# Macaron transformer block: half FFN, stick-breaking attention, half FFN

A Trainium2 kernel in Tile, and a series of changes to it. Each change is traced through the code, then its result is given.

The kernel runs a feed-forward half step, a stick-breaking attention step and a second feed-forward half step on 1024 tokens, which the host reverses in time. Each fp32 matmul operand is split into a high and a low F32R part (an ACT copy, then a DVE or Pool subtraction), and most products are three matmuls into one PSUM bank. Most feed-forward products use a seven-product block scheme whose hidden operands pass through DRAM `keep` tiles. Attention runs over 8 head pairs; a list `plan` of timed steps (`scores`, `turn`, `apply`, `qkv` fills, weight loads) is sorted and traced in that order. Dependencies are recorded from the traced order of accesses, and a tile that reuses a slot waits for the release of the tile before it.

## The inputs

The reference program's inputs, by name, type and shape:

~~~text
x: float32 [1, 1024, 1024]
l0_ff1_norm: float32 [1024]
l0_ff1_w_in: float32 [1024, 5632]
l0_ff1_w_out: float32 [2816, 1024]
l0_mix_norm: float32 [1024]
l0_sb_w_qkv: float32 [1024, 3072]
l0_sb_q_norm: float32 [64]
l0_sb_k_norm: float32 [64]
l0_sb_w_o: float32 [1024, 1024]
l0_ff2_norm: float32 [1024]
l0_ff2_w_in: float32 [1024, 5632]
l0_ff2_w_out: float32 [2816, 1024]
l1_ff1_norm: float32 [1024]
l1_ff1_w_in: float32 [1024, 5632]
l1_ff1_w_out: float32 [2816, 1024]
l1_mix_norm: float32 [1024]
l1_lru_w_in: float32 [1024, 2048]
l1_lru_conv_w: float32 [4, 1024]
l1_lru_conv_b: float32 [1024]
l1_lru_w_r: float32 [16, 64, 64]
l1_lru_b_r: float32 [1024]
l1_lru_w_i: float32 [16, 64, 64]
l1_lru_b_i: float32 [1024]
l1_lru_lambda: float32 [1024]
l1_lru_w_o: float32 [1024, 1024]
l1_ff2_norm: float32 [1024]
l1_ff2_w_in: float32 [1024, 5632]
l1_ff2_w_out: float32 [2816, 1024]
~~~

## The kernel

This version passes the check below.

~~~python
from contextlib import ExitStack, contextmanager
from functools import partial
import concourse.bass as bass
import concourse.tile as tile
from concourse import mybir
from concourse._compat import with_exitstack
from concourse.masks import make_identity
F32 = mybir.dt.float32
F32R = mybir.dt.float32r
I32 = mybir.dt.int32
AF = mybir.ActivationFunctionType
ALU = mybir.AluOpType
AX = mybir.AxisListType
PSUM = bass.MemoryType.PSUM
P = 128
T = 1024
D = 1024
F = 2816
H = 16
DH = 64
NT = T // P
KD = D // P
NJ = F // P
NP = H // 2
EPS = 1e-6
NHALF = 512
ORDER = (4, 5, 6, 7, 0, 1, 2, 3)
BANKS = {"bz": 3, "bq": 2, "bt": 2, "bo": 1, "ka": 2, "kc": 2, "kb": 4, "ma": 4, "mb": 4}
ON_POOL = {"wo0", "wo1", "wo2", "wo3", "xl0", "xl2", "xl3", "xl4"}
PARTS = {"a": 9.0, "b": 14.0, "c": 21.0, "d": 17.0}
PAIR = sum(PARTS.values())
UNITS = {"a": (1, 1), "b": (0, 0), "c": (1, 0), "d": (0, 1)}
BEFORE = {"a": (0, 1), "b": (1, 1), "c": (0, 0), "d": (1, 0)}
FILLS = {"a": 3, "b": 6, "c": 8, "d": 7}
LOADS = (("a", 6.0), ("b", 8.0), ("d", 2.0), ("d", 8.0))
SHARES = (("b", 6.0), ("b", 11.0), ("c", 3.0), ("c", 9.0), ("c", 15.0), ("d", 1.5), ("d", 5.0), ("d", 8.5))
TURN, APPLY = 4.0, 2.3
RAW = 6
RH = 4
H_TILES = 8
U_TILES = 18
PLACES = (9, 10, 11, 12, 8, 13, 14, 15, 4, 5, 6, 7, 3, 0, 2, 1)
IN_TURN = ("ka", "kc", "kb", "ma", "mb")
CHUNK = 256
NQ = NJ // 2
CHUNKS = ((0, 1), (2, 3), (4, 5), (6, 7), (8, 9), (10,))
SEVEN = (
    (5, "ma", True, (((0, 0), -1), ((0, 1), 1))),
    (1, "mb", True, (((0, 0), 1), ((1, 1), 1))),
    (4, "ma", True, (((1, 0), 1),)),
    (3, "mb", True, (((0, 1), 1), ((1, 1), 1))),
    (7, "ma", False, (((0, 0), 1),)),
    (2, "mb", True, (((1, 0), 1), ((1, 1), -1))),
    (6, "ma", True, (((1, 1), 1),)),
)
EARLY_CHUNKS = 3
BY_BLOCK = 3
SOON = 40
ON_POOL_H = {2: (1,), 6: (1, 3, 5)}
W_OF = {
    1: ((0, 0), (1, 1), "add"), 2: ((0, 0),), 3: ((0, 1), (1, 1), "subtract"), 4: ((1, 0), (0, 0), "subtract"),
    5: ((1, 1),), 6: ((0, 0), (0, 1), "add"), 7: ((1, 0), (1, 1), "add"),
}
H_OF = {
    1: ((0, 0), (1, 1), "add"), 2: ((0, 1), (1, 1), "add"), 3: ((0, 0),), 4: ((1, 1),), 5: ((0, 0), (1, 0), "add"),
    6: ((0, 1), (0, 0), "subtract"), 7: ((1, 0), (1, 1), "subtract"),
}
SHARE = 7
EARLY = ("bq",)
ROUND = ("bq", "bt", "bq", "bt", "bo")
@with_exitstack
def macaron_kernel(ctx, tc, x, g1, w1_in, w1_out, gm, w_qkv, gq, gk, w_o, g2, w2_in, w2_out, out):
    nc = tc.nc
    act, dve, pool_e, pe, sp = nc.scalar, nc.vector, nc.gpsimd, nc.tensor, nc.sync
    cpool = ctx.enter_context(tc.tile_pool(name="cpool", bufs=1))
    dram = ctx.enter_context(tc.tile_pool(name="dram", bufs=1, space=bass.MemoryType.DRAM))
    turn = [0]
    place = {"u": 0, "rp": 0, "raw": 0, "rh": 0, "h": 0}
    def lane(name):
        return pool_e if name in ON_POOL else dve
    @contextmanager
    def pools(*names, side=None):
        with ExitStack() as s:
            yield {n: s.enter_context(tc.tile_pool(name=n, bufs=2, side=side, reuse_waits="tile")) for n in names}
    psum = []
    @contextmanager
    def banks(name):
        with tc.tile_pool(name=name, bufs=1, space=PSUM, reuse_waits="tile") as p:
            psum.append((p, {}))
            yield
            psum.pop()
    @contextmanager
    def as_at(mark):
        now = tc.cur_priority
        tc.cur_priority = mark
        yield
        tc.cur_priority = now
    @contextmanager
    def sooner(n):
        n = min(n, tc.cur_priority)
        tc.cur_priority -= n
        yield
        tc.cur_priority += n
    def bank(tag):
        p, used = psum[-1]
        if tag not in IN_TURN:
            return p.tile([P, NHALF], F32, name=tag, bufs=BANKS[tag])
        i = used[tag] = (used.get(tag, -1) + 1) % BANKS[tag]
        return p.tile([P, NHALF], F32, name=f"{tag}{i}", bufs=1)
    def any_bank(tags=ROUND):
        turn[0] += 1
        return bank(tags[turn[0] % len(tags)])
    below = cpool.tile([P, 16], F32, name="below")
    ident = cpool.tile([P, P], F32, name="ident")
    make_identity(nc, ident)
    xh = cpool.tile([P, KD, T], F32R, name="xh")
    xl = cpool.tile([P, KD, T], F32R, name="xl")
    above = cpool.tile([P, 112], F32, name="above")
    pool_e.memset(below, 0.0)
    pool_e.memset(above, 0.0)
    x_keep = [dram.tile([T, D], F32, name=f"x_keep{i}") for i in range(2)]
    o_keep = dram.tile([NP * P, T], F32, name="o_keep")
    def split(raw, hi, lo, engine=None):
        act.activation(hi, raw, AF.Copy)
        (engine or dve).tensor_tensor(lo, raw, hi.bitcast(F32), op=ALU.subtract)
    def rsqrt(pool, ss, inv_n, y=None):
        shape = list(ss.shape)
        a, u = (pool.tile(shape, F32, name=f"rs_{n}", bufs=2 if y is None else 1) for n in "au")
        if y is None:
            y = pool.tile(shape, F32, name="rs_y")
            dve.tensor_scalar(a, ss, inv_n, EPS, op0=ALU.mult, op1=ALU.add)
        else:
            act.activation(a, ss, AF.Copy, scale=inv_n, bias=EPS)
        dve.tensor_scalar(y.bitcast(I32), a.bitcast(I32), -0.5, -550020641.0, op0=ALU.mult, op1=ALU.add)
        for _ in range(3):
            dve.scalar_tensor_tensor(out=u, in0=y, scalar=0.5, in1=a, op0=ALU.mult, op1=ALU.mult)
            dve.tensor_tensor(u, u, y, op=ALU.mult)
            dve.scalar_tensor_tensor(out=y, in0=u, scalar=1.5, in1=y, op0=ALU.subtract, op1=ALU.mult)
        return y
    def load_gain(pl, g):
        t = pl["xs"].tile([P, D], F32, name="gain", bufs=1)
        sp.dma_start(t, g.broadcast_to([P, D]))
        return t
    HALVES = [slice(c * NHALF, (c + 1) * NHALF) for c in range(2)]
    def rows(tb):
        return slice(tb * P, (tb + 1) * P)
    def squares(pl, row, tbs, ss, halves=(0, 1)):
        for i, tb in enumerate(tbs):
            for h in halves:
                junk = pl["hs"].tile([P, NHALF], F32, name="hs", bufs=1)
                act.activation(junk, row(tb, h), AF.Square, accum_out=ss[:, i, h : h + 1])
    def norm(pl, row, tbs, gain, ss=None):
        n = len(tbs)
        if ss is None:
            ss = pl["xs"].tile([P, n, 2], F32, name="ss")
            squares(pl, row, tbs, ss)
        st = pl["xs"].tile([P, n], F32, name="st")
        dve.tensor_tensor(st, ss[:, :, 0], ss[:, :, 1], op=ALU.add)
        r = rsqrt(pl["xs"], st, 1.0 / D)
        turns = []
        for i, tb in enumerate(tbs):
            xs = pl["xs"].tile([P, D], F32, name="xs")
            for h in range(2):
                dve.scalar_tensor_tensor(
                    out=xs[:, HALVES[h]], in0=row(tb, h), scalar=r[:, i : i + 1], in1=gain[:, HALVES[h]],
                    op0=ALU.mult, op1=ALU.mult,
                )
            turns.append(partial(turned, xs, tb))
        return turns
    def turned(xs, tb, bk, tl=None):
        for d in range(2):
            tp = bank(bk)
            for k in range(4):
                pe.transpose(tp[:, k * P : (k + 1) * P], xs[:, (4 * d + k) * P : (4 * d + k + 1) * P], ident)
            dst = (slice(None), slice(4 * d, 4 * d + 4), slice(tb * P, (tb + 1) * P))
            tp = tp.rearrange("p (k c) -> p k c", c=P)
            split(tp, xh[dst], xl[dst])
            if tl is None:
                continue
            q = (slice(None), slice(None), slice(tb % 4 * P, (tb % 4 + 1) * P))
            t1, t2, t3, t4 = (t[q] for t in tl)
            if tb >= 4:
                act.activation(t4 if d else t1, tp, AF.Copy)
            elif d == 0:
                act.activation(t3, tp, AF.Copy)
                dve.tensor_tensor(t1, tp, t1, op=ALU.subtract)
            else:
                dve.tensor_tensor(t3, tp, t3, op=ALU.subtract)
                dve.tensor_tensor(t2, tp, t1, op=ALU.subtract)
                pool_e.tensor_tensor(t4, t4, t2, op=ALU.subtract)
    def mm3(dst, pairs, start=True, stop=True, onto=False):
        n = len(pairs)
        for i, ((ah, al), (bh, bl)) in enumerate(pairs):
            pe.matmul(dst, ah, bh, start=start and i == 0, stop=False, skip_group_check=onto)
            pe.matmul(dst, ah, bl, start=False, stop=False, skip_group_check=onto)
            pe.matmul(dst, al, bh, start=False, stop=stop and i == n - 1, skip_group_check=onto)
    def mixed(pl):
        return [pl[f"tl{i}"].tile([P, 4, NHALF], F32, name=f"tl{i}", bufs=1) for i in range(4)]
    def in_turn(pl, name, n, shape, dt):
        i = place[name] % n
        place[name] += 1
        return pl[f"{name}{i}"].tile(shape, dt, name=name, bufs=1)
    def raw_tile(pl):
        return in_turn(pl, "raw", RAW, [P, D], F32)
    def stream(pl, w_in, q, part):
        c0 = part * F + q * 2 * P
        halves = []
        for d in range(2):
            raw = raw_tile(pl).rearrange("p (k c) -> p k c", k=4)
            sp.dma_start(
                raw, w_in[d * NHALF : (d + 1) * NHALF, c0 : c0 + 2 * P].rearrange("(k p) c -> p k c", p=P)
            )
            halves.append(raw)
        return halves
    def columns(raw, j):
        return raw[:, :, j * P : (j + 1) * P]
    def operand_raw(pl, w_out, keep, m, c):
        qs = CHUNKS[c]
        n = len(qs)
        w_q = w_out.rearrange("(q j p) c -> p q j c", j=2, p=P)
        parts = []
        for j, h in W_OF[m][:2]:
            parts.append(raw_tile(pl).rearrange("p (q c) -> p q c", q=2)[:, :n])
            sp.dma_start(parts[-1], w_q[:, qs[0] : qs[0] + n, j, HALVES[h]])
        h = in_turn(pl, "rh", RH, [P, D], F32) if "rh0" in pl else raw_tile(pl)
        parts.append(h.rearrange("p (q c) -> p q c", q=2)[:, :n])
        sp.dma_start(parts[-1], keep[m][c])
        return parts
    def u_tile(pl):
        return in_turn(pl, "u", U_TILES, [P, 4, P], F32R)
    def small(pl, name):
        if name == "h":
            return in_turn(pl, "h", H_TILES, [P, NHALF], F32)
        return pl[name].tile([P, NHALF], F32, name=name, bufs={"s": 5, "sf": 4, "g": 5}[name])
    def unit(pl, src, engine):
        hi, lo = u_tile(pl), u_tile(pl)
        split(src, hi, lo, engine)
        return hi, lo
    T0, T1 = HALVES[1], HALVES[0]
    def first_pair(pl, raws, turns):
        place["u"] = place["h"] = 0
        us = {
            (j, part): [unit(pl, columns(raws[part][d], j), pool_e) for d in range(2)]
            for j in range(2)
            for part in range(2)
        }
        turns = list(turns)
        hb = {}
        for t, c in ((0, T0), (1, T1)):
            ps = {key: bank("ka" if key[1] == 0 else "kc") for key in us}
            for c0 in range(0, NHALF, CHUNK):
                cc = slice(c.start + c0, c.start + c0 + CHUNK)
                for key, w in us.items():
                    if key == (1, 1) and turns:
                        turns.pop(0)()
                    mm3(
                        ps[key][:, c0 : c0 + CHUNK],
                        [
                            ((w[k // 4][0][:, k % 4], w[k // 4][1][:, k % 4]), (xh[:, k, cc], xl[:, k, cc]))
                            for k in range(KD)
                        ],
                    )
            for j in range(2):
                h = small(pl, "h")
                g = pl[f"h{place['h'] + 3}"].tile([P, NHALF], F32, name="h", bufs=1)
                act.activation(g, ps[j, 0], AF.Silu)
                dve.tensor_tensor(h, ps[j, 1], g, op=ALU.mult)
                hb[j, t] = h
        return hb
    def ffn_in(pl, w_in, keep, tl, hb, right, last):
        def put(q, hb):
            c = next(i for i, qs in enumerate(CHUNKS) if q in qs)
            for m in (3, 4, 1, 2, 6, 5, 7):
                of = H_OF[m]
                src = hb[of[0]]
                if len(of) == 3:
                    src = small(pl, "h")
                    dve.tensor_tensor(src, hb[of[0]], hb[of[1]], op=getattr(ALU, of[2]))
                sp.dma_start(keep[m][c][:, q - CHUNKS[c][0], :], src)
        parts = []
        for i in (0, 1, 3):
            hi, lo = (pl[f"t{i}{n}"].tile([P, 4, NHALF], F32R, name=f"t{i}{n}", bufs=1) for n in "hl")
            for k in (slice(0, 2), slice(2, 4)):
                split(tl[i][:, k], hi[:, k], lo[:, k])
            parts.append([(hi[:, k], lo[:, k]) for k in range(4)])
        split(tl[2], xh[:, 0:4, T1], xl[:, 0:4, T1])
        right.close()
        def quarter(d, c):
            return [(xh[:, 4 * d + k, c], xl[:, 4 * d + k, c]) for k in range(4)]
        b11, b21, b22 = quarter(0, T0), quarter(1, T0), quarter(1, T1)
        t1, t2, t4 = parts
        t3 = quarter(0, T1)
        def prepare(raw):
            a11, a12, a21, a22 = (columns(raw[d], j) for j in range(2) for d in range(2))
            f = {}
            us = {}
            def mix(n, x, y, op):
                f[n] = small(pl, "sf").rearrange("p (k c) -> p k c", c=P)
                dve.tensor_tensor(f[n], x, y, op=op)
            us["a11"] = unit(pl, a11, pool_e)
            mix("s1", a21, a22, ALU.add)
            us["s1"] = unit(pl, f["s1"], pool_e)
            mix("s2", f["s1"], a11, ALU.subtract)
            us["a12"] = unit(pl, a12, pool_e)
            us["s2"] = unit(pl, f["s2"], pool_e)
            mix("s4", a12, f["s2"], ALU.subtract)
            us["s4"] = unit(pl, f["s4"], pool_e)
            mix("s3", a11, a21, ALU.subtract)
            us["s3"] = unit(pl, f["s3"], pool_e)
            us["a22"] = unit(pl, a22, pool_e)
            return us
        def product(b, w, xs, fresh):
            mm3(b, [((w[0][:, k], w[1][:, k]), xs[k]) for k in range(4)], start=fresh, onto=not fresh)
        def seven(us, result):
            def copy(b):
                s = small(pl, "s")
                act.activation(s, b, AF.Copy)
                return s
            def out(j, t, b, s):
                dve.tensor_tensor(result(j, t), b, s, op=ALU.add)
            a, c = bank("ka"), bank("kc")
            product(a, us["a11"], b11, True)
            s1 = copy(a)
            product(c, us["s1"], t1, True)
            s5 = copy(c)
            b = bank("kb")
            product(b, us["a12"], b21, True)
            out(0, 0, b, s1)
            product(a, us["s2"], t2, False)
            s2 = copy(a)
            product(c, us["s4"], b22, False)
            out(0, 1, c, s2)
            product(a, us["s3"], t3, False)
            s3 = copy(a)
            out(1, 1, a, s5)
            b = bank("kb")
            product(b, us["a22"], t4, True)
            out(1, 0, b, s3)
        more = ExitStack()
        pl = pl | more.enter_context(pools("sf", "s", "g", side="right"))
        before = hb
        for q in range(1, NQ):
            gs, hb = {}, {}
            def gate(j, t):
                gs[j, t] = small(pl, "g")
                return gs[j, t]
            def up(j, t):
                hb[j, t] = small(pl, "h")
                return hb[j, t]
            with sooner(SOON if q == 1 else 0):
                us = prepare(stream(pl, w_in, q, 0))
            seven(us, gate)
            if q == 1:
                put(0, before)
            for g in gs.values():
                act.activation(g, g, AF.Silu)
            us = prepare(stream(pl, w_in, q, 1))
            if q == NQ - 1:
                last()
            seven(us, up)
            for k, h in hb.items():
                pool_e.tensor_tensor(h, h, gs[k], op=ALU.mult)
            put(q, hb)
        more.close()
    def ffn_out(pl, w_out, keep, x_from, ahead, at):
        place["rp"] = 0
        x_sb = [pl[f"x{h}"].tile([P, NT, NHALF], F32, name=f"x{h}", bufs=1) for h in range(2)]
        def room(n):
            i = PLACES[place["rp"] % len(PLACES)]
            place["rp"] += 1
            return pl[f"rp{i}"].tile([P, 2, NHALF], F32R, name="rp", bufs=1)[:, :n]
        def operands(m, c):
            n = len(CHUNKS[c])
            *w, h = ahead.pop((m, c), None) or operand_raw(pl, w_out, keep, m, c)
            if len(w) == 2:
                dve.tensor_tensor(w[0], w[0], w[1], op=getattr(ALU, W_OF[m][2]))
            wh, wl, hh, hl = (room(n) for _ in range(4))
            split(w[0], wh, wl, pool_e)
            split(h, hh, hl, pool_e if c in ON_POOL_H.get(m, ()) else dve)
            return (wh, wl), (hh, hl)
        def load(th, h):
            for tb in range(4 * (1 - th), 4 * (1 - th) + 4):
                sp.dma_start(x_sb[h][:, tb, :], x_from[rows(tb), HALVES[h]])
        open_banks = {}
        loaded = set()
        for m, tag, fresh, goes in SEVEN:
            last = m == SEVEN[-1][0]
            if fresh:
                open_banks[tag] = [bank(tag) for _ in range(4)]
            bs = open_banks[tag]
            ops = [operands(m, c) for c in range(len(CHUNKS))]
            for (th, h), _ in goes:
                if (th, h) not in loaded:
                    load(th, h)
                    loaded.add((th, h))
            def add(ts, cs):
                for c in cs:
                    (wh, wl), (hh, hl) = ops[c]
                    for i, q in enumerate(CHUNKS[c]):
                        for t in ts:
                            s = slice(t * P, (t + 1) * P)
                            mm3(
                                bs[t], [((hh[:, i, s], hl[:, i, s]), (wh[:, i], wl[:, i]))],
                                fresh and q == 0, q == NQ - 1, not fresh,
                            )
            n = len(CHUNKS) - BY_BLOCK if last else len(CHUNKS)
            for c in range(n):
                add(range(4), [c])
                at(x_sb, m, c)
            for t in range(4):
                add([t], range(n, len(CHUNKS)))
                for (th, h), sign in goes:
                    xc = x_sb[h][:, 4 * (1 - th) + t, :]
                    dve.scalar_tensor_tensor(
                        out=xc, in0=bs[t], scalar=0.5 * sign, in1=xc, op0=ALU.mult, op1=ALU.add
                    )
                if last:
                    at(x_sb, m, f"block {t}")
            at(x_sb, m, "end")
    def keeps(name):
        return {
            m: [dram.tile([P, len(qs), NHALF], F32, name=f"{name}_{m}_{c}") for c, qs in enumerate(CHUNKS)]
            for m in range(1, 8)
        }
    STREAM = (
        *(f"u{i}" for i in range(8, 16)), *(f"h{i}" for i in range(H_TILES)), *(f"u{i}" for i in range(8)),
        *(f"u{i}" for i in range(16, U_TILES)),
    )
    SECOND = (*(f"rh{i}" for i in range(RH)), *(f"rp{i}" for i in range(len(PLACES))), "x0", "x1")
    RAWS = [f"raw{i}" for i in range(RAW)]
    MIXED = [f"tl{i}" for i in (0, 1, 3, 2)]
    SPLIT = [f"t{i}{n}" for i in (0, 1, 3) for n in "hl"]
    def early(pl, w_out, keep, ahead):
        for c in range(EARLY_CHUNKS):
            m = SEVEN[0][0]
            ahead[m, c] = operand_raw(pl, w_out, keep, m, c)
    keep = keeps("k1")
    pending = []
    with pools(*RAWS) as pr:
        ops = {}
        right = ExitStack()
        tl = mixed(right.enter_context(pools(*MIXED, side="right")))
        with banks("ps1"), pools(*STREAM) as pa:
            with pools("x") as px, pools("xs", "hs", side="right") as pl:
                rows_of = {}
                def load_x(tbs):
                    for tb in tbs:
                        rows_of[tb] = px["x"].tile([P, D], F32, name="x", bufs=NT)
                        sp.dma_start(rows_of[tb], x[rows(tb), :])
                def normed(tbs):
                    pending.extend(norm(pl, lambda tb, h: rows_of[tb][:, HALVES[h]], tbs, gain))
                def turn_rows(tbs):
                    while pending:
                        pending.pop(0)("kb", tl)
                    if tbs:
                        normed(tbs)
                load_x(ORDER[:2])
                gain = load_gain(pl, g1)
                ahead = [stream(pr, w1_in, 0, 0)]
                load_x(ORDER[2:4])
                ahead.append(stream(pr, w1_in, 0, 1))
                load_x(ORDER[4:])
                normed(ORDER[:2])
                turn_rows(ORDER[2:4])
                hb = first_pair(
                    pa | pr, ahead, [lambda i=i: turn_rows(ORDER[i : i + 2]) for i in (4, 6, 8)]
                )
            with pools(*SPLIT) as pt:
                ffn_in(pa | pr | pt, w1_in, keep, tl, hb, right, lambda: early(pr, w1_out, keep, ops))
        norms = ExitStack()
        pn = norms.enter_context(pools("xs", "hs", side="right"))
        with banks("ps2"), pools(*SECOND) as pl:
            gain_m = load_gain(pn, gm)
            half = pn["xs"].tile([P, 4, 2], F32, name="half", bufs=1)
            def at(x_sb, m, where):
                def row(tb, h):
                    return x_sb[h][:, tb, :]
                def store(tbs, hs):
                    for tb in tbs:
                        for h in hs:
                            sp.dma_start(x_keep[0][rows(tb), HALVES[h]], row(tb, h))
                def turn_rows(bk, n):
                    for _ in range(n):
                        pending.pop(0)(bk)
                if (m, where) == (7, "end"):
                    pending.extend(norm(pn, row, (4, 5), gain_m))
                    store((4, 5, 6, 7), (0, 1))
                elif (m, where) == (2, 3):
                    turn_rows("ma", 2)
                elif (m, where) == (2, "end"):
                    squares(pn, row, range(4), half, (0,))
                    pending.extend(norm(pn, row, (6, 7), gain_m))
                    store(range(4), (0,))
                elif m == 6 and str(where).startswith("block"):
                    t = int(where[-1])
                    turn_rows("mb", (2, 0, 1, 1)[t])
                    squares(pn, row, (t,), half[:, t : t + 1], (1,))
                    pending.extend(norm(pn, row, (t,), gain_m, half[:, t : t + 1]))
                    store((t,), (1,))
            ffn_out(pl | pr, w1_out, keep, x, ops, at)
    on_banks = ExitStack()
    on_banks.enter_context(banks("psa"))
    marks = []
    with ExitStack() as stack:
        pl = dict(stack.enter_context(pools(
            "raw_qkv", "wq1", "wq0", "wq2", "wq3", "vst0", "qk1", "qk0", "vst1", "st1", "st0", "sq",
        )))
        g_sb = []
        for nm, src in (("gq", gq), ("gk", gk)):
            t = cpool.tile([P, 1], F32, name=nm + "_sb")
            sp.dma_start(t, src)
            g_sb.append(t)
        def weights_of(p, state):
            wh, wl = state["wq"] = {}, {}
            def step(k):
                if k % 4 == 0:
                    wq = pl[f"wq{(2 * p + k // 4) % 4}"]
                    state["h"], state["l"] = (wq.tile([P, 4, 3 * P], F32R, name=f"wq{n}", bufs=1) for n in "hl")
                h_, l_ = state["h"], state["l"]
                raw = pl["raw_qkv"].tile([P, 2, 3, P], F32, name="raw_qkv")
                src = w_qkv[k * P : (k + 2) * P, :].rearrange("(k p) (a c) -> p k a c", p=P, a=3)
                for i in range(2):
                    sp.dma_start(raw[:, i], src[:, i, :, p * P : (p + 1) * P])
                ks = slice(k % 4, k % 4 + 2)
                split(raw.rearrange("p k a c -> p k (a c)"), h_[:, ks], l_[:, ks], pool_e)
                for i in range(2):
                    wh[k + i], wl[k + i] = h_[:, k % 4 + i, :], l_[:, k % 4 + i, :]
            return [partial(step, k) for k in ((4, 6, 0, 2) if p == 0 else (0, 2, 4, 6))]
        def qkv(p, state):
            def start(half):
                if half:
                    state["v"] = pl[f"vst{p % 2}"].tile([P, NT, 4, DH], F32R, name="vst", bufs=1)
                state["qk", half] = pl[f"qk{half}"].tile([P, 4, 6, DH], F32, name=f"qk{half}", bufs=1)
                state["ssq"] = pl["sq"].tile([P, 4, 4], F32, name="ssq", bufs=1)
            def step(half, i, ks):
                if i == 0 and ks.start == 0:
                    start(half)
                if ks.start == 0:
                    state["ps"] = bank("bq")
                room, ps = state["ps"][:, 3 * P :], state["ps"][:, : 3 * P]
                wh, wl = state["wq"]
                t = rows(half * 4 + i)
                mm3(ps, [((xh[:, k, t], xl[:, k, t]), (wh[k], wl[k])) for k in ks], ks.start == 0, ks.stop == KD)
                if ks.stop == KD:
                    finish(half, i, ps, room)
            def finish(half, i, ps, room):
                qk, ssq, vst = state["qk", half], state["ssq"], state["v"]
                sq = pl["sq"].tile([P, 4, DH], F32, name="sq")
                act.activation(sq.rearrange("p a b -> p (a b)"), ps[:, : 2 * P], AF.Square)
                act.activation(qk[:, i, 0:4].rearrange("p a b -> p (a b)"), ps[:, : 2 * P], AF.Copy)
                pv = ps[:, 2 * P :].rearrange("p (a b) -> p a b", b=DH)
                vh = vst[:, half * 4 + i, 0:4:3, :]
                act.activation(vh, pv, AF.Copy)
                dve.tensor_tensor(vst[:, half * 4 + i, 1:3, :], pv, vh.bitcast(F32), op=ALU.subtract)
                dve.tensor_reduce(out=ssq[:, i, :], in_=sq, axis=AX.X, op=ALU.add)
                if i < 3:
                    return
                y = rsqrt(pl["sq"], ssq.rearrange("p a b -> p (a b)"), 1.0 / DH, room[:, :16])
                y = y.rearrange("p (a b) -> p a b", b=4)
                r = pl["sq"].tile([P, 4, 4], F32, name="r", bufs=1)
                dve.tensor_scalar(r[:, :, 0:2], y[:, :, 2:4], 1.0, None, op0=ALU.mult)
                rk = r[:, :, 1:2].unsqueeze(3).to_broadcast([P, 4, 2, DH])
                kv = qk[:, :, 3:4, :].to_broadcast([P, 4, 2, DH])
                pool_e.tensor_tensor(qk[:, :, 4:6, :], kv, rk, op=ALU.mult)
                for to in (3, 2):
                    rk = r[:, :, 0:1].to_broadcast([P, 4, DH])
                    pool_e.tensor_tensor(qk[:, :, to, :], qk[:, :, 2, :], rk, op=ALU.mult)
                f = state["f", half] = pl["sq"].tile([P, 2, 4, 2], F32, name=f"f{half}")
                for n, c in enumerate((0.125, -0.125)):
                    dve.tensor_scalar(f[:, n], y[:, :, 0:2], c, None, op0=ALU.mult)
            return [
                partial(step, half, i, ks)
                for half in (1, 0)
                for i in range(4)
                for ks in (range(0, 3), range(3, 6), range(6, KD))
            ]
        def turned_qk(qk, a0):
            tp = bank("bz")
            for i in range(4):
                src = qk[:, i, a0 : a0 + 2, :].rearrange("p a b -> p (a b)")
                pe.transpose(tp[:, i * P : (i + 1) * P], src, ident)
            return tp
        def parts(tp, g, hi, lo):
            act.activation(hi, tp, AF.Copy, scale=g)
            dve.scalar_tensor_tensor(out=lo, in0=tp, scalar=g, in1=hi.bitcast(F32), op0=ALU.mult, op1=ALU.subtract)
        def prep_q(state, half):
            tp = turned_qk(state["qk", half], 0)
            for i in range(2):
                own, other = slice(i * DH, (i + 1) * DH), slice((1 - i) * DH, (2 - i) * DH)
                q_s = state["q", i, half] = pl[f"st{half}"].tile([P, NHALF], F32R, name=f"q_s{half}")
                parts(tp[own], g_sb[0][own], q_s[own], q_s[other])
        def prep_k(state, hd, half):
            kh_s, kl_s = state["k", hd, half] = [
                pl[f"st{half}"].tile([P, NHALF], F32R, name=f"k{n}_s{half}") for n in "hl"
            ]
            parts(turned_qk(state["qk", half], 2 + 2 * hd), g_sb[1], kh_s, kl_s)
        def scores(state, hd, half):
            w = state["w", hd, half] = {}
            def step(tb, kb):
                L = T - tb * P
                if kb == half:
                    t = pl["w"].tile([P, T - tb % 4 * P], F32, name=f"w{hd}{tb % 4}", bufs=1)
                    om = t[:, L : 2 * L] if half else pl["om"].tile([P, T], F32, name="om")
                    state["om"], w[tb] = om, t[:, :L]
                om, wt = state["om"], w[tb]
                q = state["q", hd, half][:, (tb % 4) * P : (tb % 4 + 1) * P]
                s0 = max(tb * P, kb * NHALF)
                n = (kb + 1) * NHALF - s0
                c0 = s0 - tb * P
                off = P if n == P else 0
                z = bank("bz")
                keys = slice(s0 - off - kb * NHALF, NHALF)
                for i in range(2):
                    pe.matmul(z[:, : off + n], q, state["k", hd, kb][i][:, keys], start=i == 0, stop=i == 1)
                z = z[:, off : off + n]
                for to, sign in ((wt[:, c0 : c0 + n], 0), (z, 1)):
                    act.activation(to, z, AF.Sigmoid, scale=state["f", half][:, sign, tb % 4, hd : hd + 1])
                least = first[:, P : P + 1].to_broadcast([P, n]) if c0 else first[:, :n]
                dve.tensor_tensor_scan(
                    om[:, c0 : c0 + n], z, least, initial=om[:, c0 - 1 : c0] if c0 else 0.0,
                    op0=ALU.mult, op1=ALU.max,
                )
                if c0 == 0:
                    pool_e.memset(wt[:, 0:1], 0.0)
                c1 = max(c0, 1)
                pool_e.tensor_tensor(wt[:, c1 : c0 + n], wt[:, c1 : c0 + n], om[:, c1 - 1 : c0 + n - 1], op=ALU.mult)
            return [partial(step, tb, kb) for tb in range(half * 4, half * 4 + 4) for kb in range(half, 2)]
        def values(state, p, hd, half):
            own, other = slice(hd * DH, (hd + 1) * DH), slice((1 - hd) * DH, (2 - hd) * DH)
            tb0 = half * 4
            now = {}
            def turn(sb):
                w = state["w", hd, half]
                n_tb = min(4, sb - tb0 + 1)
                n = n_tb * P
                tp = bank("bt")
                for i in range(n_tb):
                    c = (sb - tb0 - i) * P
                    pe.transpose(tp[:, i * P : (i + 1) * P], w[tb0 + i][:, c : c + P], ident)
                th, tl = now[sb] = [pl["th"].tile([P, NHALF], F32R, name=n) for n in ("th", "tl")]
                if n_tb == 1:
                    for t in (th, tl):
                        pool_e.memset(t[:, P : 2 * P].bitcast(F32), 0.0)
                split(tp[:, :n], th[:, :n], tl[:, :n])
            def apply(sb):
                if hd == 0 and sb == NT - 1:
                    state["o", half] = pl["o"].tile([P, NHALF], F32, name=f"o{half}", bufs=1)
                if sb == NT - 1:
                    now["o"] = bank("bo")
                ot = now["o"]
                n = max(min(4, sb - tb0 + 1), 2) * P
                vv = state["v"][:, sb, 2 * hd : 2 * hd + 2, :].rearrange("p a b -> p (a b)")
                for i, t in enumerate(now.pop(sb)):
                    pe.matmul(ot[:, :n], vv, t[:, :n], start=sb == NT - 1 and i == 0, stop=sb == tb0 and i == 1)
                if sb > tb0:
                    return
                o = state["o", half]
                act.activation(o[own, :], ot[other, :], AF.Copy)
                dve.tensor_tensor(o[own, :], ot[own, :], o[own, :], op=ALU.add)
                if hd == 1 and p < NP - 2:
                    sp.dma_start(o_keep[rows(p), HALVES[half]], o)
                elif hd == 1 and (p, half) != (NP - 2, 1):
                    split_o(state, p, half)
            sbs = range(NT - 1, tb0 - 1, -1)
            return [(partial(turn, sb), partial(apply, sb)) for sb in sbs]
        def split_o(state, p, half):
            split(state["o", half], xh[:, p, HALVES[half]], xl[:, p, HALVES[half]])
        states = [{} for _ in range(NP)]
        plan = []
        def spread(steps, t0, t1, at=0.5):
            plan.extend((t0 + (t1 - t0) * (i + at) / len(steps), f) for i, f in enumerate(steps))
        steps = qkv(0, states[0])
        for f in weights_of(0, states[0]):
            f()
        for i, f in enumerate(steps[:12]):
            f()
        while pending:
            pending.pop(0)("bt")
        norms.close()
        pl.update(stack.enter_context(pools("om", "w", "first", "th", "o")))
        first = pl["first"].tile([P, NHALF], F32, name="first", bufs=1)
        pool_e.memset(first, 0.0)
        dve.tensor_copy(first[:, :P], ident)
        spread(steps[12:], -26.0, -6.0)
        spread(weights_of(1, states[1]), -20.0, -2.0)
        for p in range(-1, NP):
            this = states[p] if p >= 0 else None
            nxt = states[p + 1] if p < NP - 1 else None
            start, t = {}, PAIR * p
            for part, span in PARTS.items():
                start[part], t = t, t + span
            def put(part, t, f):
                plan.append((start[part] + t, f))
            for part, span in PARTS.items():
                state = nxt if part == "d" else this
                if state is not None:
                    spread(scores(state, *UNITS[part]), start[part], start[part] + span, 0.5)
                if this is not None:
                    groups = values(this, p, *BEFORE[part])
                    for i, (to_turn, to_apply) in enumerate(groups):
                        t = TURN + (span - TURN) * i / len(groups)
                        put(part, t, to_turn)
                        put(part, t + APPLY, to_apply)
            if nxt is not None:
                if p >= 0:
                    fills = qkv(p + 1, nxt)
                    for part, span in PARTS.items():
                        for i in range(FILLS[part]):
                            put(part, span * (i + 0.5) / FILLS[part], fills.pop(0))
                put("c", 15.0, partial(prep_q, nxt, 1))
                put("c", 17.5, partial(prep_k, nxt, 0, 1))
                put("d", 8.0, partial(prep_k, nxt, 1, 1))
            if this is not None:
                put("a", 5.0, partial(prep_q, this, 0))
                put("a", 7.5, partial(prep_k, this, 0, 0))
                put("b", 8.0, partial(prep_k, this, 1, 0))
            if 0 <= p < NP - 2:
                for at, f in zip(LOADS, weights_of(p + 2, states[p + 2])):
                    put(*at, f)
            if p == NP - 2:
                put("c", 10.0, partial(split_o, this, p, 1))
                put("d", 16.5, lambda: marks.append(tc.cur_priority))
            if p == NP - 1:
                for at in SHARES:
                    put(*at, lambda: marks.append(tc.cur_priority))
        for _, f in sorted(plan, key=lambda e: e[0]):
            f()
    right = ExitStack()
    tl = mixed(right.enter_context(pools(*MIXED, side="right")))
    keep = keeps("k2")
    after = ExitStack()
    pr = after.enter_context(pools(*RAWS))
    pn = norms.enter_context(pools("xs", "hs", side="right"))
    with pools("pb", "x0", "pa", "pc", "x1") as pl:
        pl = pl | pr | pn
        x_sb = [pl[f"x{h}"].tile([P, NT, NHALF], F32, name=f"x{h}", bufs=1) for h in range(2)]
        def out_weights(c, k, name):
            raw = raw_tile(pl)
            sp.dma_start(
                raw.rearrange("p (k c) -> p k c", k=2),
                w_o[k * P : (k + 2) * P, c].rearrange("(k p) c -> p k c", p=P),
            )
            h_, l_ = (pl[name].tile([P, D], F32R, name=name, bufs=4) for _ in range(2))
            split(raw, h_, l_, lane(f"wo{k // 2}") if c is HALVES[0] else dve)
            return [(h_[:, s], l_[:, s]) for s in HALVES]
        def project(tb, ks, h, tags):
            o = any_bank(tags)
            t = rows(tb)
            mm3(o, [((xh[:, k, t], xl[:, k, t]), wo[k]) for k in ks])
            dve.tensor_tensor(x_sb[h][:, tb, :], o, x_sb[h][:, tb, :], op=ALU.add)
        wo = []
        for k in range(0, NP, 2):
            with as_at(marks[0]):
                wo += out_weights(HALVES[0], k, "pb" if k < 4 else "pa")
                for i in range(k, min(k + 2, NP - 2)):
                    ro = raw_tile(pl)
                    sp.dma_start(ro, o_keep[rows(i), :])
                    split(ro, xh[:, i, :], xl[:, i, :], lane(f"xl{i}"))
        with as_at(marks[0]):
            for tb in ORDER:
                sp.dma_start(x_sb[0][:, tb, :], x_keep[0][rows(tb), HALVES[0]])
        for i, tb in enumerate(ORDER):
            with as_at(marks[1 + i]):
                project(tb, range(SHARE), 0, EARLY)
        for tb in ORDER:
            sp.dma_start(x_sb[1][:, tb, :], x_keep[0][rows(tb), HALVES[1]])
        gain = load_gain(pl, g2)
        for tb in ORDER:
            project(tb, range(SHARE, NP), 0, ROUND)
        wo = []
        for k in range(0, NP, 2):
            wo += out_weights(HALVES[1], k, "pb" if k < 4 else "pc")
        ahead = [stream(pr, w2_in, 0, part) for part in range(2)]
        for i, tb in enumerate(ORDER):
            project(tb, range(NP), 1, ("bt",))
            while pending:
                pending.pop(0)("bq", tl)
            for h, c in enumerate(HALVES):
                sp.dma_start(x_keep[1][rows(tb), c], x_sb[h][:, tb, :])
            if i % 2:
                pending.extend(norm(pl, lambda tb, h: x_sb[h][:, tb, :], ORDER[i - 1 : i + 1], gain))
    on_banks.close()
    def turn_rest():
        while pending:
            pending.pop(0)("kb", tl)
        norms.close()
    ops = {}
    with banks("ps3"), pools(*STREAM) as pa:
        hb = first_pair(pa | pr, ahead, [turn_rest])
        with pools(*SPLIT) as pt:
            ffn_in(pa | pr | pt, w2_in, keep, tl, hb, right, lambda: early(pr, w2_out, keep, ops))
    with banks("ps4"), pools(*SECOND) as pl:
        def at(x_sb, m, where):
            tbs, hs = (), ()
            if (m, where) == (7, "end"):
                tbs, hs = (4, 5, 6, 7), (0, 1)
            elif (m, where) == (2, "end"):
                tbs, hs = range(4), (0,)
            elif m == 6 and str(where).startswith("block"):
                tbs, hs = (int(where[-1]),), (1,)
            for tb in tbs:
                for h in hs:
                    sp.dma_start(out[rows(tb), HALVES[h]], x_sb[h][:, tb, :])
        ffn_out(pl | pr, w2_out, keep, x_keep[1], ops, at)
    after.close()
def kernel(**inputs):
    import numpy as np
    import concourse.bacc as bacc
    from concourse.bass_utils import run_bass_kernel_spmd
    def row(g):
        return np.asarray(g).reshape(1, D)
    def twice(g):
        return np.ascontiguousarray(np.concatenate([g, g]).reshape(P, 1))
    arrays = {
        "x": np.ascontiguousarray(np.asarray(inputs["x"])[0, ::-1]),
        "g1": row(inputs["l0_ff1_norm"]),
        "w1_in": inputs["l0_ff1_w_in"],
        "w1_out": inputs["l0_ff1_w_out"],
        "gm": row(inputs["l0_mix_norm"]),
        "w_qkv": inputs["l0_sb_w_qkv"],
        "gq": twice(inputs["l0_sb_q_norm"]),
        "gk": twice(inputs["l0_sb_k_norm"]),
        "w_o": inputs["l0_sb_w_o"],
        "g2": row(inputs["l0_ff2_norm"]),
        "w2_in": inputs["l0_ff2_w_in"],
        "w2_out": inputs["l0_ff2_w_out"],
    }
    arrays = {k: np.ascontiguousarray(v) for k, v in arrays.items()}
    nc = bacc.Bacc("TRN2", target_bir_lowering=False, num_devices=1, dynamic_dma_scratch_size=2048)
    aps = {
        k: nc.dram_tensor(k, v.shape, mybir.dt.from_np(v.dtype), kind="ExternalInput").ap()
        for k, v in arrays.items()
    }
    aps["out"] = nc.dram_tensor("out", (T, D), F32, kind="ExternalOutput").ap()
    with tile.TileContext(nc) as tc:
        macaron_kernel(tc, **aps)
    r = run_bass_kernel_spmd(nc, [arrays], core_ids=[0])
    return np.ascontiguousarray(r.results[0]["out"][::-1])[None]
~~~

## The check

Each version is built for the chip and then run in the instruction-level simulator with its race detector on. The run must end, and the outputs must be finite and agree with the reference within bounds. A version can fail by a data race (a PSUM bank conflict among them), a semaphore race, a deadlock, NaN or inf, wrong values, a read of memory that it has not written, or a refusal by the build. The simulator fills memory that was never written with NaN and refuses most reads of bytes that still belong to an earlier tile. Tile gives a tile its slot at its first write; tiles of one tag take their slots in the order in which the code first writes them, while other ready work may be reordered; a deadlock over slots is found when the kernel is built.

## Change 1, to the kernel above

~~~diff
--- before.py
+++ after.py
@@ -27,11 +27,11 @@
 ORDER = (4, 5, 6, 7, 0, 1, 2, 3)
 BANKS = {"bz": 3, "bq": 2, "bt": 2, "bo": 1, "ka": 2, "kc": 2, "kb": 4, "ma": 4, "mb": 4}
 ON_POOL = {"wo0", "wo1", "wo2", "wo3", "xl0", "xl2", "xl3", "xl4"}
-PARTS = {"a": 9.0, "b": 14.0, "c": 21.0, "d": 17.0}
+PARTS = {"a": 10.0, "b": 14.0, "c": 21.0, "d": 16.0}
 PAIR = sum(PARTS.values())
 UNITS = {"a": (1, 1), "b": (0, 0), "c": (1, 0), "d": (0, 1)}
 BEFORE = {"a": (0, 1), "b": (1, 1), "c": (0, 0), "d": (1, 0)}
-FILLS = {"a": 3, "b": 6, "c": 8, "d": 7}
+FILLS = {"a": 4, "b": 6, "c": 8, "d": 6}
 LOADS = (("a", 6.0), ("b", 8.0), ("d", 2.0), ("d", 8.0))
 SHARES = (("b", 6.0), ("b", 11.0), ("c", 3.0), ("c", 9.0), ("c", 15.0), ("d", 1.5), ("d", 5.0), ("d", 8.5))
 TURN, APPLY = 4.0, 2.3
@@ -522,8 +522,11 @@
                 for i in range(2):
                     sp.dma_start(raw[:, i], src[:, i, :, p * P : (p + 1) * P])
                 ks = slice(k % 4, k % 4 + 2)
-                split(raw.rearrange("p k a c -> p k (a c)"), h_[:, ks], l_[:, ks], pool_e)
+                raw = raw.rearrange("p k a c -> p k (a c)")
+                act.activation(h_[:, ks], raw, AF.Copy)
                 for i in range(2):
+                    k_ = k % 4 + i
+                    pool_e.tensor_tensor(l_[:, k_, :], raw[:, i, :], h_[:, k_, :].bitcast(F32), op=ALU.subtract)
                     wh[k + i], wl[k + i] = h_[:, k % 4 + i, :], l_[:, k % 4 + i, :]
             return [partial(step, k) for k in ((4, 6, 0, 2) if p == 0 else (0, 2, 4, 6))]
         def qkv(p, state):
@@ -559,12 +562,12 @@
                 y = y.rearrange("p (a b) -> p a b", b=4)
                 r = pl["sq"].tile([P, 4, 4], F32, name="r", bufs=1)
                 dve.tensor_scalar(r[:, :, 0:2], y[:, :, 2:4], 1.0, None, op0=ALU.mult)
-                rk = r[:, :, 1:2].unsqueeze(3).to_broadcast([P, 4, 2, DH])
-                kv = qk[:, :, 3:4, :].to_broadcast([P, 4, 2, DH])
+                rk = r[:, :, 0:1].unsqueeze(3).to_broadcast([P, 4, 2, DH])
+                kv = qk[:, :, 2:3, :].to_broadcast([P, 4, 2, DH])
                 pool_e.tensor_tensor(qk[:, :, 4:6, :], kv, rk, op=ALU.mult)
-                for to in (3, 2):
-                    rk = r[:, :, 0:1].to_broadcast([P, 4, DH])
-                    pool_e.tensor_tensor(qk[:, :, to, :], qk[:, :, 2, :], rk, op=ALU.mult)
+                for to in (2, 3):
+                    rk = r[:, :, 1:2].to_broadcast([P, 4, DH])
+                    pool_e.tensor_tensor(qk[:, :, to, :], qk[:, :, 3, :], rk, op=ALU.mult)
                 f = state["f", half] = pl["sq"].tile([P, 2, 4, 2], F32, name=f"f{half}")
                 for n, c in enumerate((0.125, -0.125)):
                     dve.tensor_scalar(f[:, n], y[:, :, 0:2], c, None, op0=ALU.mult)
@@ -593,7 +596,7 @@
             kh_s, kl_s = state["k", hd, half] = [
                 pl[f"st{half}"].tile([P, NHALF], F32R, name=f"k{n}_s{half}") for n in "hl"
             ]
-            parts(turned_qk(state["qk", half], 2 + 2 * hd), g_sb[1], kh_s, kl_s)
+            parts(turned_qk(state["qk", half], 4 - 2 * hd), g_sb[1], kh_s, kl_s)
         def scores(state, hd, half):
             w = state["w", hd, half] = {}
             def step(tb, kb):
@@ -629,30 +632,36 @@
             own, other = slice(hd * DH, (hd + 1) * DH), slice((1 - hd) * DH, (2 - hd) * DH)
             tb0 = half * 4
             now = {}
-            def turn(sb):
+            def blocks(sb):
+                return min(4, sb - tb0 + 1)
+            def turn(sbs):
                 w = state["w", hd, half]
-                n_tb = min(4, sb - tb0 + 1)
-                n = n_tb * P
                 tp = bank("bt")
-                for i in range(n_tb):
-                    c = (sb - tb0 - i) * P
-                    pe.transpose(tp[:, i * P : (i + 1) * P], w[tb0 + i][:, c : c + P], ident)
-                th, tl = now[sb] = [pl["th"].tile([P, NHALF], F32R, name=n) for n in ("th", "tl")]
-                if n_tb == 1:
-                    for t in (th, tl):
-                        pool_e.memset(t[:, P : 2 * P].bitcast(F32), 0.0)
+                n = 0
+                for sb in sbs:
+                    for i in range(max(blocks(sb), 2)):
+                        c = (sb - tb0 - i) * P
+                        src = w[tb0 + i][:, c : c + P] if i < blocks(sb) else first[:, P : 2 * P]
+                        pe.transpose(tp[:, n : n + P], src, ident)
+                        n += P
+                th, tl = now[sbs] = [pl["th"].tile([P, NHALF], F32R, name=n) for n in ("th", "tl")]
                 split(tp[:, :n], th[:, :n], tl[:, :n])
-            def apply(sb):
-                if hd == 0 and sb == NT - 1:
+            def apply(sbs):
+                if hd == 0 and sbs[0] == NT - 1:
                     state["o", half] = pl["o"].tile([P, NHALF], F32, name=f"o{half}", bufs=1)
-                if sb == NT - 1:
+                if sbs[0] == NT - 1:
                     now["o"] = bank("bo")
                 ot = now["o"]
-                n = max(min(4, sb - tb0 + 1), 2) * P
-                vv = state["v"][:, sb, 2 * hd : 2 * hd + 2, :].rearrange("p a b -> p (a b)")
-                for i, t in enumerate(now.pop(sb)):
-                    pe.matmul(ot[:, :n], vv, t[:, :n], start=sb == NT - 1 and i == 0, stop=sb == tb0 and i == 1)
-                if sb > tb0:
+                c = 0
+                ts = now.pop(sbs)
+                for sb in sbs:
+                    n = max(blocks(sb), 2) * P
+                    vv = state["v"][:, sb, 2 * hd : 2 * hd + 2, :].rearrange("p a b -> p (a b)")
+                    for i, t in enumerate(ts):
+                        start, stop = sb == NT - 1 and i == 0, sb == tb0 and i == 1
+                        pe.matmul(ot[:, :n], vv, t[:, c : c + n], start=start, stop=stop)
+                    c += n
+                if sbs[-1] > tb0:
                     return
                 o = state["o", half]
                 act.activation(o[own, :], ot[other, :], AF.Copy)
@@ -661,8 +670,8 @@
                     sp.dma_start(o_keep[rows(p), HALVES[half]], o)
                 elif hd == 1 and (p, half) != (NP - 2, 1):
                     split_o(state, p, half)
-            sbs = range(NT - 1, tb0 - 1, -1)
-            return [(partial(turn, sb), partial(apply, sb)) for sb in sbs]
+            groups = [(sb,) for sb in range(NT - 1, tb0 + 1, -1)] + [(tb0 + 1, tb0)]
+            return [(partial(turn, sbs), partial(apply, sbs)) for sbs in groups]
         def split_o(state, p, half):
             split(state["o", half], xh[:, p, HALVES[half]], xl[:, p, HALVES[half]])
         states = [{} for _ in range(NP)]
~~~

The change adjusts `PARTS` and `FILLS`, subtracts the low weights per `k`, swaps the heads' duplicated-key slots in `qk`, and merges the last two value blocks into one `turn`/`apply`. Two things are to be checked: whether each column range of `th` and `tl` that `apply` multiplies holds its own block or zeros, and whether `prep_k` reads slots holding the scaled keys of head `hd`.

`groups` holds `(sb,)` for `sb` from 7 down to `tb0 + 2`, then `(tb0 + 1, tb0)`. A single group has 3 or 4 blocks, so `n` is 384 or 512 in both functions. In the merged group, block `tb0 + 1` turns two `w` slices into columns 0:256, and block `tb0` turns `w[tb0][:, 0:128]` into 256:384 and `first[:, P : 2 * P]` into 384:512. `pool_e.memset(first, 0.0)` zeroed that slice, and the identity copy touches only `first[:, :P]`. `split` writes all 512 columns, and `apply` steps `c` from 0 to 256. `start` is true only for `sb` 7, which covers all 512 columns of the bank, so every later product adds. Each range holds its own blocks or zeros.

`finish` first reads raw slot 2, the first key head, into slots 4 and 5 with `r[:, :, 0:1]`. It then overwrites slot 2 with slot 3 times `r[:, :, 1:2]`, and scales slot 3 last. `4 - 2 * hd` selects slots 4 and 5 for head 0 and slots 2 and 3 for head 1, which match. `FILLS` still sums to the 24 `qkv` steps; in pair 6 the twelfth is at 3.94 of "c", before `split_o` at 10.0, and the last at 14.67 of "d", before the half-0 `split_o` in the last `apply` at 16.59.

Verdict: it passes the check.

Result: the version passed the check.

## Change 2, on top of change 1

This one passes the check and is taken as given; a later change starts from it.

~~~diff
--- before.py
+++ after.py
@@ -522,11 +522,8 @@
                 for i in range(2):
                     sp.dma_start(raw[:, i], src[:, i, :, p * P : (p + 1) * P])
                 ks = slice(k % 4, k % 4 + 2)
-                raw = raw.rearrange("p k a c -> p k (a c)")
-                act.activation(h_[:, ks], raw, AF.Copy)
+                split(raw.rearrange("p k a c -> p k (a c)"), h_[:, ks], l_[:, ks], pool_e)
                 for i in range(2):
-                    k_ = k % 4 + i
-                    pool_e.tensor_tensor(l_[:, k_, :], raw[:, i, :], h_[:, k_, :].bitcast(F32), op=ALU.subtract)
                     wh[k + i], wl[k + i] = h_[:, k % 4 + i, :], l_[:, k % 4 + i, :]
             return [partial(step, k) for k in ((4, 6, 0, 2) if p == 0 else (0, 2, 4, 6))]
         def qkv(p, state):
~~~

## Change 3, on top of change 1

~~~diff
--- before.py
+++ after.py
@@ -26,12 +26,12 @@
 NHALF = 512
 ORDER = (4, 5, 6, 7, 0, 1, 2, 3)
 BANKS = {"bz": 3, "bq": 2, "bt": 2, "bo": 1, "ka": 2, "kc": 2, "kb": 4, "ma": 4, "mb": 4}
-ON_POOL = {"wo0", "wo1", "wo2", "wo3", "xl0", "xl2", "xl3", "xl4"}
+ON_POOL = {"wo0", "wo1", "wo2", "wo3"}
 PARTS = {"a": 10.0, "b": 14.0, "c": 21.0, "d": 16.0}
 PAIR = sum(PARTS.values())
 UNITS = {"a": (1, 1), "b": (0, 0), "c": (1, 0), "d": (0, 1)}
 BEFORE = {"a": (0, 1), "b": (1, 1), "c": (0, 0), "d": (1, 0)}
-FILLS = {"a": 4, "b": 6, "c": 8, "d": 6}
+FILLS = {"a": 3, "b": 6, "c": 8, "d": 7}
 LOADS = (("a", 6.0), ("b", 8.0), ("d", 2.0), ("d", 8.0))
 SHARES = (("b", 6.0), ("b", 11.0), ("c", 3.0), ("c", 9.0), ("c", 15.0), ("d", 1.5), ("d", 5.0), ("d", 8.5))
 TURN, APPLY = 4.0, 2.3
@@ -119,7 +119,7 @@
     pool_e.memset(below, 0.0)
     pool_e.memset(above, 0.0)
     x_keep = [dram.tile([T, D], F32, name=f"x_keep{i}") for i in range(2)]
-    o_keep = dram.tile([NP * P, T], F32, name="o_keep")
+    o_keep = [dram.tile([NP * P, T], F32, name=f"o_keep{n}") for n in "hl"]
     def split(raw, hi, lo, engine=None):
         act.activation(hi, raw, AF.Copy)
         (engine or dve).tensor_tensor(lo, raw, hi.bitcast(F32), op=ALU.subtract)
@@ -510,9 +510,9 @@
             t = cpool.tile([P, 1], F32, name=nm + "_sb")
             sp.dma_start(t, src)
             g_sb.append(t)
-        def weights_of(p, state):
+        def weights_of(p, state, behind=None):
             wh, wl = state["wq"] = {}, {}
-            def step(k):
+            def step(n, k):
                 if k % 4 == 0:
                     wq = pl[f"wq{(2 * p + k // 4) % 4}"]
                     state["h"], state["l"] = (wq.tile([P, 4, 3 * P], F32R, name=f"wq{n}", bufs=1) for n in "hl")
@@ -523,12 +523,15 @@
                     sp.dma_start(raw[:, i], src[:, i, :, p * P : (p + 1) * P])
                 ks = slice(k % 4, k % 4 + 2)
                 raw = raw.rearrange("p k a c -> p k (a c)")
+                if behind:
+                    there = behind[n]()
+                    pool_e.tensor_tensor(h_[:, k % 4, 0:1], there, there, op=ALU.mult)
                 act.activation(h_[:, ks], raw, AF.Copy)
                 for i in range(2):
                     k_ = k % 4 + i
                     pool_e.tensor_tensor(l_[:, k_, :], raw[:, i, :], h_[:, k_, :].bitcast(F32), op=ALU.subtract)
                     wh[k + i], wl[k + i] = h_[:, k % 4 + i, :], l_[:, k % 4 + i, :]
-            return [partial(step, k) for k in ((4, 6, 0, 2) if p == 0 else (0, 2, 4, 6))]
+            return [partial(step, i // 2, k) for i, k in enumerate((4, 6, 0, 2) if p == 0 else (0, 2, 4, 6))]
         def qkv(p, state):
             def start(half):
                 if half:
@@ -666,14 +669,21 @@
                 o = state["o", half]
                 act.activation(o[own, :], ot[other, :], AF.Copy)
                 dve.tensor_tensor(o[own, :], ot[own, :], o[own, :], op=ALU.add)
-                if hd == 1 and p < NP - 2:
-                    sp.dma_start(o_keep[rows(p), HALVES[half]], o)
-                elif hd == 1 and (p, half) != (NP - 2, 1):
-                    split_o(state, p, half)
+                if hd == 1 and p < NP - 1:
+                    oh, ol = (
+                        pl["w"].tile([P, T - i * P], F32R, name=f"w1{i}", bufs=1)[:, :NHALF] for i in (2, 3)
+                    )
+                    split(o, oh, ol)
+                    for to, src in zip(o_keep, (oh, ol)):
+                        sp.dma_start(to[rows(p), HALVES[half]], src.bitcast(F32))
+                elif hd == 1:
+                    split(o, xh[:, p, HALVES[half]], xl[:, p, HALVES[half]])
             groups = [(sb,) for sb in range(NT - 1, tb0 + 1, -1)] + [(tb0 + 1, tb0)]
             return [(partial(turn, sbs), partial(apply, sbs)) for sbs in groups]
-        def split_o(state, p, half):
-            split(state["o", half], xh[:, p, HALVES[half]], xl[:, p, HALVES[half]])
+        def load_o(half):
+            for i in range(NP - 1):
+                for to, src in zip((xh, xl), o_keep):
+                    sp.dma_start(to[:, i, HALVES[half]].bitcast(F32), src[rows(i), HALVES[half]])
         states = [{} for _ in range(NP)]
         plan = []
         def spread(steps, t0, t1, at=0.5):
@@ -715,7 +725,7 @@
                     fills = qkv(p + 1, nxt)
                     for part, span in PARTS.items():
                         for i in range(FILLS[part]):
-                            put(part, span * (i + 0.5) / FILLS[part], fills.pop(0))
+                            put(part, (span - (3.0 if part == "d" else 0.0)) * (i + 0.5) / FILLS[part], fills.pop(0))
                 put("c", 15.0, partial(prep_q, nxt, 1))
                 put("c", 17.5, partial(prep_k, nxt, 0, 1))
                 put("d", 8.0, partial(prep_k, nxt, 1, 1))
@@ -724,12 +734,14 @@
                 put("a", 7.5, partial(prep_k, this, 0, 0))
                 put("b", 8.0, partial(prep_k, this, 1, 0))
             if 0 <= p < NP - 2:
-                for at, f in zip(LOADS, weights_of(p + 2, states[p + 2])):
+                held = (lambda s=nxt: s["qk", 1][:, 0, 4, 0:1], lambda s=nxt: s["qk", 0][:, 2, 0, 0:1])
+                for at, f in zip(LOADS, weights_of(p + 2, states[p + 2], held)):
                     put(*at, f)
             if p == NP - 2:
-                put("c", 10.0, partial(split_o, this, p, 1))
-                put("d", 16.5, lambda: marks.append(tc.cur_priority))
+                put("c", 10.0, partial(load_o, 1))
+                put("d", 15.5, lambda: marks.append(tc.cur_priority))
             if p == NP - 1:
+                put("a", 2.5, partial(load_o, 0))
                 for at in SHARES:
                     put(*at, lambda: marks.append(tc.cur_priority))
         for _, f in sorted(plan, key=lambda e: e[0]):
@@ -761,10 +773,6 @@
         for k in range(0, NP, 2):
             with as_at(marks[0]):
                 wo += out_weights(HALVES[0], k, "pb" if k < 4 else "pa")
-                for i in range(k, min(k + 2, NP - 2)):
-                    ro = raw_tile(pl)
-                    sp.dma_start(ro, o_keep[rows(i), :])
-                    split(ro, xh[:, i, :], xl[:, i, :], lane(f"xl{i}"))
         with as_at(marks[0]):
             for tb in ORDER:
                 sp.dma_start(x_sb[0][:, tb, :], x_keep[0][rows(tb), HALVES[0]])
~~~

The change stores `o` pre-split in two `o_keep` tensors through `w12` and `w13`, reloads it with `load_o`, ties weight steps to `qk` through `behind`, and adjusts the schedule. Two things are to be checked: whether `load_o` overwrites `xh` and `xl` only after `qkv` last reads those columns, and whether each `qk` element that `held` names is written before its weight step reads it.

`load_o(1)` stands at 10.0 of part "c" in pair 6 and writes columns 512:1024 of `xh` and `xl`. `qkv(7)` reads those columns in its first 12 fills; "a" and "b" hold 9, so the twelfth is at 21 * 2.5 / 8 = 6.56 of "c". `load_o(0)` stands at 2.5 of pair 7's "a", after the last fill at 13 * 6.5 / 7 = 12.07 of the preceding "d". Both overwrites follow the reads.

The first weight step stands at 6.0 of "a" and reads `s["qk", 1][:, 0, 4, 0:1]`. The fills in "a" are at 1.67, 5.0 and 8.33. The first creates `qk1` in `start(1)`; only the third reaches `finish` and writes slots 0:4, and slot 4 comes with the twelfth. At 6.0 the new `qk1` has no write, so the Pool read has no producer to wait for, and with `bufs=1` its bytes still belong to the previous pair's `qk1`. The steps at "b" 8.0 and "d" 2.0 also read too soon, but later in the plan.

The ACT copy overwrites the product in `h_`, so no later step uses the value read; the simulator still refuses the read.

Verdict: it reads memory that it has not written, or goes out of bounds.

Result: the version read memory that it had not written, or went out of bounds.

~~~text
RuntimeError: Attempt to read data for sbuf tensor qk1_6690 (id: 1105) accessed memory that's potentially conflicting with
  - qk1_6245 (line 539, id: 1064)
~~~

## Change 4, on top of change 2

~~~diff
--- before.py
+++ after.py
@@ -27,11 +27,11 @@
 ORDER = (4, 5, 6, 7, 0, 1, 2, 3)
 BANKS = {"bz": 3, "bq": 2, "bt": 2, "bo": 1, "ka": 2, "kc": 2, "kb": 4, "ma": 4, "mb": 4}
 ON_POOL = {"wo0", "wo1", "wo2", "wo3", "xl0", "xl2", "xl3", "xl4"}
-PARTS = {"a": 10.0, "b": 14.0, "c": 21.0, "d": 16.0}
+PARTS = {"a": 9.0, "b": 14.0, "c": 21.0, "d": 17.0}
 PAIR = sum(PARTS.values())
 UNITS = {"a": (1, 1), "b": (0, 0), "c": (1, 0), "d": (0, 1)}
 BEFORE = {"a": (0, 1), "b": (1, 1), "c": (0, 0), "d": (1, 0)}
-FILLS = {"a": 4, "b": 6, "c": 8, "d": 6}
+FILLS = {"a": 3, "b": 6, "c": 8, "d": 7}
 LOADS = (("a", 6.0), ("b", 8.0), ("d", 2.0), ("d", 8.0))
 SHARES = (("b", 6.0), ("b", 11.0), ("c", 3.0), ("c", 9.0), ("c", 15.0), ("d", 1.5), ("d", 5.0), ("d", 8.5))
 TURN, APPLY = 4.0, 2.3
~~~

The change moves one unit of `PARTS` from "a" to "d" and one fill likewise, keeping the merged value blocks. Two things are to be checked: whether the last `qkv` fill of the final pair reads `xh` and `xl` before `split_o` overwrites those columns, and whether every `turn` reads its `w` tiles before the `scores` steps that next write those tags.

Pair 6 traces the 24 fills of `qkv(7)`: 3, 6, 8 and 7 per part. The first 12 read columns 512:1024, and the twelfth is at 21 * 2.5 / 8 = 6.56 of "c". `partial(split_o, this, p, 1)` stands at 10.0 of "c". The last fill, which reads columns 0:512, is at 17 * 6.5 / 7 = 15.79 of "d". The `split_o` for half 0 runs in the last `apply` of that part, at 4 + 13 * 6 / 7 + 2.3 = 17.44. Both writes are traced after the reads, so they wait for those matmuls.

Half 1 has 3 groups and half 0 has 7, so the last `turn` is at 7.33 of 9 in "a", 10.67 of 14 in "b", 18.57 of 21 in "c" and 15.14 of 17 in "d". `BEFORE` names heads 0, 1, 0, 1 where `UNITS` names 1, 0, 1, 0. The tags `w{hd}{tb % 4}` that a part's turns read are therefore next written in the following part, whose scores start after its boundary. Every transpose precedes the new tile and is an accessor its slot waits for.

Verdict: it passes the check.

Result: the version passed the check.

## Change 5, to the kernel above

~~~diff
--- before.py
+++ after.py
@@ -27,11 +27,11 @@
 ORDER = (4, 5, 6, 7, 0, 1, 2, 3)
 BANKS = {"bz": 3, "bq": 2, "bt": 2, "bo": 1, "ka": 2, "kc": 2, "kb": 4, "ma": 4, "mb": 4}
 ON_POOL = {"wo0", "wo1", "wo2", "wo3", "xl0", "xl2", "xl3", "xl4"}
-PARTS = {"a": 9.0, "b": 14.0, "c": 21.0, "d": 17.0}
+PARTS = {"a": 10.0, "b": 14.0, "c": 21.0, "d": 16.0}
 PAIR = sum(PARTS.values())
 UNITS = {"a": (1, 1), "b": (0, 0), "c": (1, 0), "d": (0, 1)}
 BEFORE = {"a": (0, 1), "b": (1, 1), "c": (0, 0), "d": (1, 0)}
-FILLS = {"a": 3, "b": 6, "c": 8, "d": 7}
+FILLS = {"a": 4, "b": 6, "c": 8, "d": 6}
 LOADS = (("a", 6.0), ("b", 8.0), ("d", 2.0), ("d", 8.0))
 SHARES = (("b", 6.0), ("b", 11.0), ("c", 3.0), ("c", 9.0), ("c", 15.0), ("d", 1.5), ("d", 5.0), ("d", 8.5))
 TURN, APPLY = 4.0, 2.3
@@ -522,8 +522,11 @@
                 for i in range(2):
                     sp.dma_start(raw[:, i], src[:, i, :, p * P : (p + 1) * P])
                 ks = slice(k % 4, k % 4 + 2)
-                split(raw.rearrange("p k a c -> p k (a c)"), h_[:, ks], l_[:, ks], pool_e)
+                raw = raw.rearrange("p k a c -> p k (a c)")
+                act.activation(h_[:, ks], raw, AF.Copy)
                 for i in range(2):
+                    k_ = k % 4 + i
+                    pool_e.tensor_tensor(l_[:, k_, :], raw[:, i, :], h_[:, k_, :].bitcast(F32), op=ALU.subtract)
                     wh[k + i], wl[k + i] = h_[:, k % 4 + i, :], l_[:, k % 4 + i, :]
             return [partial(step, k) for k in ((4, 6, 0, 2) if p == 0 else (0, 2, 4, 6))]
         def qkv(p, state):
@@ -559,12 +562,12 @@
                 y = y.rearrange("p (a b) -> p a b", b=4)
                 r = pl["sq"].tile([P, 4, 4], F32, name="r", bufs=1)
                 dve.tensor_scalar(r[:, :, 0:2], y[:, :, 2:4], 1.0, None, op0=ALU.mult)
-                rk = r[:, :, 1:2].unsqueeze(3).to_broadcast([P, 4, 2, DH])
-                kv = qk[:, :, 3:4, :].to_broadcast([P, 4, 2, DH])
+                rk = r[:, :, 0:1].unsqueeze(3).to_broadcast([P, 4, 2, DH])
+                kv = qk[:, :, 2:3, :].to_broadcast([P, 4, 2, DH])
                 pool_e.tensor_tensor(qk[:, :, 4:6, :], kv, rk, op=ALU.mult)
-                for to in (3, 2):
-                    rk = r[:, :, 0:1].to_broadcast([P, 4, DH])
-                    pool_e.tensor_tensor(qk[:, :, to, :], qk[:, :, 2, :], rk, op=ALU.mult)
+                for to in (2, 3):
+                    rk = r[:, :, 1:2].to_broadcast([P, 4, DH])
+                    pool_e.tensor_tensor(qk[:, :, to, :], qk[:, :, 3, :], rk, op=ALU.mult)
                 f = state["f", half] = pl["sq"].tile([P, 2, 4, 2], F32, name=f"f{half}")
                 for n, c in enumerate((0.125, -0.125)):
                     dve.tensor_scalar(f[:, n], y[:, :, 0:2], c, None, op0=ALU.mult)
@@ -593,7 +596,7 @@
             kh_s, kl_s = state["k", hd, half] = [
                 pl[f"st{half}"].tile([P, NHALF], F32R, name=f"k{n}_s{half}") for n in "hl"
             ]
-            parts(turned_qk(state["qk", half], 2 + 2 * hd), g_sb[1], kh_s, kl_s)
+            parts(turned_qk(state["qk", half], 4 - 2 * hd), g_sb[1], kh_s, kl_s)
         def scores(state, hd, half):
             w = state["w", hd, half] = {}
             def step(tb, kb):
~~~

The change adjusts `PARTS` and `FILLS`, subtracts the low weights per `k` on Pool, and swaps which `qk` slots hold each head's duplicated keys. Two things are to be checked: whether the slots `prep_k` turns hold head `hd`'s keys, with each raw key read before its slot is overwritten, and whether `split_o` writes `xh` only after the final pair's `qkv` fills have read those columns.

`finish` copies `ps[:, : 2 * P]` into slots 0:4 as two query heads and then two key heads. The first Pool product reads raw slot 2 and writes slots 4 and 5 with `r[:, :, 0:1]`, the first key head's scale. With `to` at 2, slot 2 receives slot 3 times `r[:, :, 1:2]`; its own raw key has been used by then. With `to` at 3, slot 3 is scaled in place, last. Slots 4 and 5 thus hold head 0 and slots 2 and 3 head 1, and `4 - 2 * hd` turns 4 for head 0 and 2 for head 1. Each key is read before it is lost and reaches its own head.

`FILLS` sums to 24. In pair 6 the twelfth fill, the last to read columns 512:1024, is at 21 * 1.5 / 8 = 3.94 of "c"; `split_o` for half 1 stands at 10.0. The last fill, on columns 0:512, is at 16 * 5.5 / 6 = 14.67 of "d". Half 0 has 8 value blocks, so its `split_o` runs at 4 + 12 * 7 / 8 + 2.3 = 16.8. Both writes are traced after the reads and wait for them.

Verdict: it passes the check.

Result: the version passed the check.

## Change 6, on top of change 1

~~~diff
--- before.py
+++ after.py
@@ -562,12 +562,12 @@
                 y = y.rearrange("p (a b) -> p a b", b=4)
                 r = pl["sq"].tile([P, 4, 4], F32, name="r", bufs=1)
                 dve.tensor_scalar(r[:, :, 0:2], y[:, :, 2:4], 1.0, None, op0=ALU.mult)
-                rk = r[:, :, 0:1].unsqueeze(3).to_broadcast([P, 4, 2, DH])
-                kv = qk[:, :, 2:3, :].to_broadcast([P, 4, 2, DH])
+                rk = r[:, :, 1:2].unsqueeze(3).to_broadcast([P, 4, 2, DH])
+                kv = qk[:, :, 3:4, :].to_broadcast([P, 4, 2, DH])
                 pool_e.tensor_tensor(qk[:, :, 4:6, :], kv, rk, op=ALU.mult)
-                for to in (2, 3):
-                    rk = r[:, :, 1:2].to_broadcast([P, 4, DH])
-                    pool_e.tensor_tensor(qk[:, :, to, :], qk[:, :, 3, :], rk, op=ALU.mult)
+                for to in (3, 2):
+                    rk = r[:, :, 0:1].to_broadcast([P, 4, DH])
+                    pool_e.tensor_tensor(qk[:, :, to, :], qk[:, :, 2, :], rk, op=ALU.mult)
                 f = state["f", half] = pl["sq"].tile([P, 2, 4, 2], F32, name=f"f{half}")
                 for n, c in enumerate((0.125, -0.125)):
                     dve.tensor_scalar(f[:, n], y[:, :, 0:2], c, None, op0=ALU.mult)
~~~

The change makes `finish` put the second key head in `qk` slots 4 and 5 and the first in slots 2 and 3, leaving `prep_k` as it is. Two things are to be checked: whether the in-place Pool writes read each raw key before its slot is overwritten, and whether the slots selected by `4 - 2 * hd` hold the keys of head `hd`.

Slots 0:4 of `qk` hold two raw query heads and then two raw key heads. The first Pool product now reads slot 3, the second key head, and writes slots 4 and 5 with `r[:, :, 1:2]`. With `to` at 3, slot 3 receives slot 2 times `r[:, :, 0:1]`; its raw key has already been read. With `to` at 2, slot 2 is scaled in place, last. No raw key is lost, and the scales match: slots 2 and 3 hold head 0, slots 4 and 5 hold head 1.

`prep_k` turns the pair that starts at `4 - 2 * hd`. For head 0 that is slots 4 and 5, the keys of head 1; for head 1 it is slots 2 and 3, the keys of head 0. `prep_q` still takes head `i` from its own rows, and `apply` still takes `state["v"]` at `2 * hd`. `scores` therefore multiplies each head's queries by the other head's keys, in both halves of all 8 pairs. Every slot is written and the sigmoids stay bounded, so nothing stops the run; the attention weights are wrong, and the output misses the reference.

Verdict: it gives wrong values.

Result: the version gave wrong values.

~~~text
output 0 (1, 1024, 1024): relative error 4.983e-01 (under 2e-2 is asked for); farthest at (0, 488, 289): -0.5169773101806641 for -66.60025024414062
~~~
